# A change to a kernel

A Trainium2 kernel in Tile. Each change is traced through the code before it is run; then its result is given, and at the end why.

## The inputs

From the reference program:

~~~python
D_MODEL = 1024
BATCH = 1
SEQ = 512
DEPTH = 2
A_PATTERNS = ((128, 1), (512, 4), (2048, 16))
A_GROUPS = 3
A_HEADS = 8
A_HEAD_DIM = 64
A_WIDTH = A_HEADS * A_HEAD_DIM
A_BLOCK = 128
M_HEADS = 16
M_Q_LORA = 256
M_KV_LORA = 128
M_NOPE = 64
M_ROPE = 32
M_V = 64
M_WIDTH = M_HEADS * M_V
ROPE_THETA = 10000.0
Q_BLOCK = 128
REL_BUCKETS = 32
REL_MAX_DIST = 2048
N_BIAS_HEADS = A_GROUPS * A_HEADS
EPS = 1e-6
NEG_INF = -1e30
SPLIT_SIZES = (3 * A_GROUPS * A_WIDTH, A_WIDTH, M_Q_LORA, M_KV_LORA, M_ROPE, M_WIDTH, 2 * D_MODEL)
D_IN = sum(SPLIT_SIZES)
SPLIT_IDX = tuple(sum(SPLIT_SIZES[:i + 1]) for i in range(len(SPLIT_SIZES) - 1))
CONV_WIDTH = D_MODEL
CONV_K = 3
POOL_WIDTH = D_MODEL
POOL_GROUPS = 4
POOL_WINDOWS = (2, 4, 8, 16)
N_HEADS = 16
N_KV_HEADS = 4
HEAD_DIM = D_MODEL // N_HEADS
WINDOW = 128
BLOCK = 128
N_BUCKETS = 32
MAX_DISTANCE = 128
N_BRANCHES = 3
D_FF = -(-8 * D_MODEL // (3 * 256)) * 256
NEG_INF_2 = -1e30
Q_WIDTH = N_HEADS * HEAD_DIM
def setup_inputs(seed=0):
    out = dict(first_inputs(seed))
    for name, value in second_inputs(seed + 1).items():
        if name != "x":
            out[name + "_2"] = value
    return out
def setup_inputs(seed=0):
    import zlib
    import numpy as np
    out = dict(_drawn_inputs(seed))
    spreads = {}
    factors = {'b_ada': 8.0,
     'norm_g': 8.0,
     'q_norm_g': 8.0,
     'kv_norm_g': 8.0,
     'final_norm_g': 12.909,
     'pool_scale_2': 15.353,
     'attn_sink_2': 64.0,
     'g_ffn_2': 3.027,
     'g_final_2': 8.057,
     'g_mix_2': 2.85,
     'rel_bias_2': 6.016}
    for name, (base, spread) in spreads.items():
        noise = np.random.default_rng([zlib.crc32(name.encode()), seed]).standard_normal(out[name].shape)
        drawn = base * np.exp(spread * noise) if base else spread * noise
        out[name] = __import__('jax').numpy.asarray(drawn.astype(out[name].dtype))
    for name, factor in factors.items():
        out[name] = (out[name] * factor).astype(out[name].dtype)
    return out
~~~

## The kernel

This version passes the check below. Parts that the changes do not touch are left out, as marked.

~~~python
import numpy as np
import concourse.bacc as bacc
import concourse.bass as bass
import concourse.tile as tile
from concourse import mybir
from concourse.bass_utils import run_bass_kernel_spmd
from concourse.masks import make_identity
F32 = mybir.dt.float32
F32R = mybir.dt.float32r
BF16 = mybir.dt.bfloat16
I32 = mybir.dt.int32
AF = mybir.ActivationFunctionType
ALU = mybir.AluOpType
AX = mybir.AxisListType
P = 128
S = 512
D = 1024
# ... lines 18 to 23 stand in the diff
MH = 16
MLA_SCALE = 96 ** -0.5
O_Z = 3 * AG * AW
O_CQ = O_Z + AW
O_CKV = O_CQ + 256
O_KR = O_CKV + 128
O_MZ = O_KR + 32
O_MG = O_MZ + 1024
B_B, B_C, B_X, B_U, B_Q = 0, 1024, 2048, 3072, 4096
# ... lines 33 to 41 left out
def shape_constants():
# ... lines 43 to 59 left out
    for g, w in enumerate(POOL_W):
        for t in range(w // 2):
            edge[g, t] = w / (t + w // 2)
        for t in range(S - w // 2 + 1, S):
            edge[g, 16 - (S - t)] = w / (S - t + w // 2)
# ... lines 65 to 68 left out
    small = np.ascontiguousarray(np.concatenate([mask, edge, freq, sign], axis=1), np.float32)
    return np.concatenate([hot1, hot2], axis=1), small
class Weight:
# ... lines 72 to 98 stand in the diff
    def __init__(self, nc, tc, ctx, ap):
        self.nc, self.tc, self.ap = nc, tc, ap
        pool = lambda name, bufs=1, **k: ctx.enter_context(tc.tile_pool(name=name, bufs=bufs, **k))
        self.cp = pool("const")
        self.tp = pool("t", self.TS)
        self.rp = pool("raw", self.RAW)
        self.hp = pool("hilo", self.HL)
        self.pp = pool("prob", 4)
        self.sp = pool("small", 6)
        self.bp = pool("bias", 2)
        self.psp = pool("psum", 8, space=bass.MemoryType.PSUM)
        self.dp = pool("dram", 1, space=bass.MemoryType.DRAM)
        self.n = 0
# ... lines 112 to 115 left out
        return self.tp.tile(list(shape), dt, tag="t", name=self.name("t"))
    def ps(self):
        return self.psp.tile([P, S], F32, tag="ps", name=self.name("ps"))
    def small(self, n):
        return self.sp.tile([P, n], F32, tag=f"s{n}", name=self.name("sm"))
    def const(self, shape, dt=F32):
        nm = self.name("c")
        return self.cp.tile(list(shape), dt, tag=nm, name=nm)
    def split(self, y, shift=None):
        nc = self.nc
        hi, lo = self.t(F32R), self.t(F32R)
        if shift is None:
            nc.scalar.copy(hi, y)
            nc.vector.tensor_tensor(lo, y, hi.bitcast(F32), ALU.subtract)
        else:
            nc.scalar.activation(hi, y, AF.Identity, bias=shift)
            nc.vector.scalar_tensor_tensor(lo, y, shift, hi.bitcast(F32), ALU.add, ALU.subtract)
        return hi, lo
    def mm3(self, out, w, x, start, stop):
        mm = self.nc.tensor.matmul
# ... lines 136 to 156 stand in the diff
        for a in range(0, kt, step):
            b = min(kt, a + step)
            def fn(tiles, a=a, b=b):
                if a == 0:
                    box["ps"] = [self.ps() for _ in range(4)]
                (hi, lo), = tiles
                xs = x()
                for i in range(4):
                    ps = box["ps"][i][:, :n]
                    for k in range(a, b):
                        s = slice((k - a) * n, (k - a + 1) * n)
                        xh, xl = xs[i][k]
                        mm = self.nc.tensor.matmul
                        mm(ps, lhsT=xh, rhs=hi[:, s], start=k == 0, stop=False)
                        mm(ps, lhsT=xl, rhs=hi[:, s], start=False, stop=False)
                        mm(ps, lhsT=xh, rhs=lo[:, s], start=False, stop=k == kt - 1)
                    if b == kt:
                        evac(i, ps)
            out.append(Item((b - a) * 4 * 648 * n // 512, fn, [Weight((b - a) * n, lay_out(get, cols, a, b))]))
        return out
    def square_into(self, acc, y):
        nc = self.nc
        if acc is None:
            acc = self.t()
            nc.scalar.activation(acc, y, AF.Square)
            return acc
        sq = self.t()
# ... lines 184 to 194 stand in the diff
        nc.vector.reciprocal(rc, rc)
        nc.vector.tensor_tensor(e, rc, rc, ALU.mult)
        nc.vector.tensor_tensor(e, e, v, ALU.mult)
        nc.vector.tensor_scalar(e, e, -0.5, 1.5, ALU.mult, ALU.add)
        nc.vector.tensor_tensor(rc, rc, e, ALU.mult)
        dg = self.t()
        nc.vector.tensor_tensor(
            dg.rearrange("p (j q) -> p j q", j=4), self.ident.unsqueeze(1).to_broadcast([P, 4, P]),
            rc.unsqueeze(2).to_broadcast([P, 4, P]), ALU.mult)
        out = self.ps()
        nc.tensor.matmul(out, lhsT=self.ones, rhs=dg, start=True, stop=True)
        return out
# ... lines 207 to 214 left out
        self.ones = self.const([P, P])
# ... lines 216 to 218 left out
        self.cols = self.const(list(ap["cols"].shape))
# ... lines 220 to 295 left out
        for h2 in range(2):
# ... lines 297 to 306 left out
        for h2 in range(2):
            nc.gpsimd.dma_start(bt[:, 384 * h2:384 * h2 + 384], self.view(self.rows2, (2 * j + h2) * P * NT2 + 127, [[NT2 - 1, P], [1, 384]]))
        return bt
    def ada_weights(self, l):
# ... lines 311 to 319 left out
        order = list(range(8, 16)) + list(range(8)) + list(range(16, 24))
# ... lines 321 to 328 left out
    def col(self, name, l=None):
        a, n = COLS[name]
        if l is not None:
            n //= DEPTH
            a += l * n
        return self.cols[:, a:a + n]
    def first_layer(self, l):
        nc = self.nc
        st = self.st
        get = lambda name: (lambda inputs: inputs[name][l])
        w_in = get("w_in")
        H = lambda: st["h"]
# ... lines 341 to 347 stand in the diff
            for k in range(KD):
                y = self.normed(xs[k], self.gs[l][:, k:k + 1], r)
                st["h"].append(self.split(y, self.mod[l][:, k:k + 1]))
        head = [Item(2000, norm, [w for w in self.ada[l][:16]])]
        def cq_evac(ps, i):
# ... lines 353 to 355 left out
            st["cqa"] = self.square_into(st.get("cqa"), y)
        def ckv_evac(ps):
# ... lines 358 to 360 left out
            st["cka"] = self.square_into(None, y)
        def kr_evac(ps):
            t1, t2 = self.t(), self.t()
            nc.vector.tensor_tensor(t1[64:96], ps[64:96], self.rope[64:96], ALU.mult)
            nc.vector.tensor_tensor(t2[64:96], ps[96:128], self.rope[96:128], ALU.mult)
# ... lines 366 to 376 stand in the diff
            lat += self.proj(w_in, rng(O_CQ + i * P, P), D, H, lambda ps, i=i: cq_evac(ps, i))
        lat += self.proj(w_in, rng(O_CKV, P), D, H, ckv_evac)
        kr = np.arange(32) + O_KR
        lat += self.proj(w_in, np.concatenate([kr, np.roll(kr, 16)] * 2), D, H, kr_evac)
# ... lines 381 to 385 left out
        vals = []
        for g in range(AG):
            def x(g=g):
                return [[(hi[:, i * P:(i + 1) * P], lo[:, i * P:(i + 1) * P]) if g == 0 else (pv(hi)[:, i, :], pv(lo)[:, i, :])
                         for hi, lo in st["h"]] for i in range(4)]
# ... lines 391 to 402 left out
        def qk(hp):
            out = []
            for g in range(AG):
                for what in range(2):
                    out += self.proj(w_in, rng((what * 3 + g) * AW + hp * P, P), D, H,
                                     lambda ps, what=what, g=g: qk_evac(ps, hp, what, g))
            return out
        def z_evac(ps, key):
            s, y = self.t(), self.t()
            nc.scalar.activation(s, ps, AF.Sigmoid)
            nc.vector.tensor_tensor(y, ps, s, ALU.mult)
            st[key] = y
        SEG = ((0, 256), (256, 384), (384, 512))
        def scores(hp, h2, b):
# ... lines 417 to 431 stand in the diff
                q, k = st["qk", hp, 0, 0], st["qk", hp, 1, 0]
                nc.tensor.matmul(ps[:, lo:256], lhsT=q[rows, b * P:(b + 1) * P], rhs=k[rows, max(b - 1, 0) * P:(b + 1) * P], start=True, stop=True)
                for g in (1, 2):
# ... lines 435 to 441 stand in the diff
                        out=pr[:, s], in0=ps[:, s], in1=st["bias"][:, 512 * h2 + s.start:512 * h2 + s.stop], scale=1.0, scalar=NEG,
                        op0=ALU.add, op1=ALU.max, accum_out=ml[:, 0, g, h2, b:b + 1])
                nc.vector.tensor_scalar(nm[:, :, h2, b], ml[:, 0, :, h2, b], -1.0, None, ALU.mult)
                for g in range(3):
                    s = slice(lo if g == 0 else SEG[g][0], SEG[g][1])
                    nc.scalar.activation(pr[:, s], pr[:, s], AF.Exp, bias=nm[:, g, h2, b:b + 1], accum_out=ml[:, 1, g, h2, b:b + 1])
# ... lines 448 to 454 stand in the diff
                    nc.gpsimd.tensor_copy(uv[:, v, 0], ml[:, v, 0])
                for b in range(4):
                    for p in range(4):
                        nc.gpsimd.tensor_copy(uv[32 * p:32 * p + 32, :, 1:3, :, b], ml[32 * b:32 * b + 32, :, 1:3, :, p])
                m, e = self.small(8), self.small(24)
                mv = m.rearrange("p (h b) -> p h b", h=2)
                ev = e.rearrange("p (g h b) -> p g h b", g=3, h=2)
                nc.vector.tensor_tensor(mv, uv[:, 0, 0], uv[:, 0, 1], ALU.max)
                nc.vector.tensor_tensor(mv, mv, uv[:, 0, 2], ALU.max)
                nc.vector.tensor_tensor(ev, uv[:, 0], mv.unsqueeze(1).to_broadcast([P, 3, 2, 4]), ALU.subtract)
                nc.scalar.activation(e, e, AF.Exp)
                le, s = self.small(24), self.small(8)
                lv = le.rearrange("p (g h b) -> p g h b", g=3, h=2)
                nc.vector.tensor_tensor(lv, uv[:, 1], ev, ALU.mult)
                nc.vector.tensor_tensor(s, le[:, 0:8], le[:, 8:16], ALU.add)
                nc.vector.tensor_tensor(s, s, le[:, 16:24], ALU.add)
                nc.vector.reciprocal(s, s)
                cf = self.small(24)
                nc.vector.tensor_tensor(ev, ev, s.rearrange("p (h b) -> p h b", h=2).unsqueeze(1).to_broadcast([P, 3, 2, 4]), ALU.mult)
                cv = cf.rearrange("p (g h b) -> p g h b", g=3, h=2)
                nc.gpsimd.tensor_copy(cv[:, 0], ev[:, 0])
# ... lines 476 to 487 stand in the diff
                    nc.vector.tensor_scalar(pr[:, s], pr[:, s], cv[:, g, h2, b:b + 1], None, ALU.mult)
                ps = self.ps()
                for c in range(lo, 512, P):
# ... lines 491 to 497 stand in the diff
                if b == 0:
                    st["po"] = self.ps()
                    nc.tensor.matmul(st["po"], lhsT=self.zeros[:, 0:P], rhs=self.zeros, start=True, stop=False)
                po = st["po"]
                todo = [(1, b, 256, None), (2, b, 384, None), (0, b, 128, b)]
                if b:
                    todo.append((0, b - 1, 0, b))
                for n, (g, blk, c, nat) in enumerate(todo):
                    for h2 in range(2):
# ... lines 507 to 513 stand in the diff
                    nc.vector.tensor_tensor(pv(y), po.rearrange("f (p i) -> f p i", p=4), pv(st.pop(("z", hp))), ALU.mult)
                    st["ya", hp] = y
# ... lines 516 to 535 stand in the diff
            hi, lo = st["ckvn"][0]
            return [[(hi[:, i * P:(i + 1) * P], lo[:, i * P:(i + 1) * P])] for i in range(4)]
        def evac(i, ps):
            y = self.t()
            (nc.scalar.copy if i % 2 else nc.vector.tensor_copy)(y, ps)
# ... lines 541 to 548 stand in the diff
        rng = lambda a, n: slice(a, a + n)
        def split_ya(_):
            st["yas"] = [self.split(st.pop(("ya", i))) for i in range(4)]
        def ga_evac(ps):
# ... lines 553 to 555 left out
        def oa_evac(ps, f):
            y = self.t()
            nc.vector.tensor_tensor(y, ps, st.pop("sg"), ALU.mult)
            st["A", f] = y
            if f == 7:
                st.pop("yas")
        out_a = [Item(0, split_ya)]
        for f in range(8):
            out_a += self.proj(w_in, rng(O_MG + f * P, P), D, H, ga_evac)
            out_a += self.proj(get("w_out_a"), rng(f * P, P), 512, lambda: st["yas"], lambda ps, f=f: oa_evac(ps, f))
        def uq_evac(ps, h):
            y, t1, t2 = self.t(), self.t(), self.t()
            nc.scalar.copy(y[0:64], ps[0:64])
            nc.vector.tensor_tensor(t1[64:96], ps[64:96], self.rope[64:96], ALU.mult)
            nc.vector.tensor_tensor(t2[64:96], ps[96:128], self.rope[96:128], ALU.mult)
            nc.gpsimd.tensor_tensor(y[64:96], t1[64:96], t2[64:96], ALU.add)
# ... lines 572 to 575 left out
        def heads(j):
            out = []
            for h in (2 * j, 2 * j + 1):
                rope = np.arange(32) + h * 96 + 64
                cols = np.concatenate([np.arange(64) + h * 96, rope, np.roll(rope, 16)])
                out += self.proj(get("w_uq"), cols, 256, lambda: st["cq"], lambda ps, h=h: uq_evac(ps, h))
            cols = np.concatenate([np.arange(64) + h * P for h in (2 * j, 2 * j + 1)])
            out += self.proj(get("w_ukv"), cols, 128, lambda: st["ckvn"], lambda ps: ukv_evac(ps, j))
            return out
        def mz_evac(ps, j):
            s, y = self.t(), self.t()
            nc.scalar.activation(s, ps, AF.Sigmoid)
            nc.vector.tensor_tensor(y, ps, s, ALU.mult)
            st["mz", j] = y
        SEG = (0, 128, 384, 768, 1280)
        def scores(h, b):
            def fn(_):
                if b == 0:
                    st["p", h] = self.pp.tile([P, 1280], F32, tag="p", name=self.name("p"))
                    st["st", h] = self.small(16)
                pr, sm = st["p", h], st["st", h]
                n = (b + 1) * P
                ps = self.ps()
                nc.tensor.matmul(ps[:, :n], lhsT=st["q", h][0:96, b * P:(b + 1) * P], rhs=self.kh[h % 4][0:96, :n], start=True, stop=True)
                seg = pr[:, SEG[b]:SEG[b + 1]]
                nc.vector.tensor_tensor_reduce(
                    out=seg, in0=ps[:, :n], in1=self.mask[:, 512 - n:512], scale=1.0, scalar=NEG,
                    op0=ALU.add, op1=ALU.max, accum_out=sm[:, b:b + 1])
                nc.vector.tensor_scalar(sm[:, 4 + b:5 + b], sm[:, b:b + 1], -MLA_SCALE, None, ALU.mult)
                nc.scalar.activation(seg, seg, AF.Exp, bias=sm[:, 4 + b:5 + b], scale=MLA_SCALE, accum_out=sm[:, 8 + b:9 + b])
                if b == 3:
                    nc.vector.reciprocal(sm[:, 12:16], sm[:, 8:12])
                    st.pop(("q", h))
            return Item(220 * (b + 1), fn)
        def turn(h, k):
            def fn(_):
                pr, sm = st["p", h], st["st", h]
                if k == 0:
                    for b in range(4):
                        seg = pr[:, SEG[b]:SEG[b + 1]]
                        nc.vector.tensor_scalar(seg, seg, sm[:, 12 + b:13 + b], None, ALU.mult)
                ps = self.ps()
                for b in range(k, 4):
# ... lines 619 to 625 stand in the diff
                if k == 0:
                    st["po"] = self.ps()
                po = st["po"]
# ... lines 629 to 656 stand in the diff
            y = self.t()
            nc.vector.tensor_tensor(y, ps, st.pop("sg"), ALU.mult)
            nc.vector.tensor_tensor(y, y, st.pop(("A", f)), ALU.add)
            st["mg"].append(self.split(y))
# ... lines 661 to 664 left out
        def begin(_):
            st["mg"] = []
        out += [Item(0, split_ym), Item(0, begin)]
# ... lines 668 to 670 left out
        def x_load(_):
            gate = self.mod[l][:, 16:24]
            nc.vector.tensor_tensor(gate, gate, self.col("b_ada", l)[:, 16:24], ALU.add)
            st["xr"] = []
            for k in range(KD):
                x = self.t()
                nc.gpsimd.dma_start(x, st["xd"][:, k * S:(k + 1) * S])
                st["xr"].append(x)
        def wo_evac(ps, f):
            x = st["xr"][f]
            nc.vector.scalar_tensor_tensor(x, ps, self.mod[l][:, 16 + f:17 + f], x, ALU.mult, ALU.add)
            st["acc"] = self.square_into(st.get("acc"), x)
            if l + 1 < DEPTH:
                if f == 0:
                    st["xd"] = self.dp.tile([P, KD * S], F32, name=self.name("xd"))
                nc.gpsimd.dma_start(st["xd"][:, f * S:(f + 1) * S], x)
            if f == 7:
                st["x"] = st.pop("xr")
# ... lines 689 to 699 stand in the diff
            for k in range(KD):
# ... lines 701 to 707 stand in the diff
        w_in = get("w_in_2")
        H = lambda: st["h"]
# ... lines 710 to 716 stand in the diff
                    st["xd"] = self.dp.tile([P, KD * S], F32, name=self.name("xd"))
                    for k, x in enumerate(st.pop("x")):
                        nc.gpsimd.dma_start(st["xd"][:, k * S:(k + 1) * S], x)
            return Item(2000, fn)
# ... lines 721 to 737 left out
        qp = [self.proj(w_in, rng(B_Q + j * P, P), D, H, lambda ps, j=j: q_evac(ps, j)) for j in range(8)]
        head = [norm("g_mix_2")]
# ... lines 740 to 744 left out
        def scores(h, b):
            j, h2 = h // 2, h % 2
            def fn(_):
# ... lines 748 to 756 left out
                pr, sm = st["p", h], st["st", h]
# ... lines 758 to 774 left out
        def turn(h, k):
            def fn(_):
                pr, sm = st["p", h], st["st", h]
                if k == 0:
                    for b in range(4):
                        seg = pr[:, SEG[b]:SEG[b + 1]]
                        nc.vector.tensor_scalar(seg, seg, sm[:, 12 + b:13 + b], None, ALU.mult)
                q0, q1 = max(k - 1, 0), min(k + 2, 4)
                ps = self.ps()
                for b in range(q0, q1):
                    c = SEG[b] + (k - LO[b]) * P
                    nc.tensor.transpose(ps[:, b * P:(b + 1) * P], pr[:, c:c + P], self.ident)
# ... lines 787 to 793 stand in the diff
                if k == 0:
                    st["po"] = self.ps()
                po = st["po"]
# ... lines 797 to 803 stand in the diff
                    st["yt", j] = y
                    st.pop(("p", 2 * j)), st.pop(("p", 2 * j + 1)), st.pop(("q", j))
                    if j == 7:
                        for i in range(4):
                            st.pop(("k", i)), st.pop(("v", i))
            return Item(650, fn)
# ... lines 810 to 813 left out
        def x_evac(ps, f):
# ... lines 815 to 819 left out
            nc.vector.scalar_tensor_tensor(y, u[:, 8:520], w[:, 3 * f + 1:3 * f + 2], y, ALU.mult, ALU.add)
            nc.vector.scalar_tensor_tensor(y, u[:, 9:521], w[:, 3 * f + 2:3 * f + 3], y, ALU.mult, ALU.add)
            st["cv"] = y
        def b_evac(ps, f):
            y = st.pop("cv")
            nc.vector.tensor_tensor(y, ps, y, ALU.mult)
            st["ya", f] = y
        conv = []
        for f in range(8):
# ... lines 829 to 842 stand in the diff
            st["sg"] = s
        def split_y(key, to):
            def fn(_):
                st[to] = [self.split(st.pop((key, i))) for i in range(8)]
            return Item(0, fn)
        def ao_evac(ps, f):
# ... lines 849 to 851 left out
            if f == 7:
                st.pop("yas")
# ... lines 854 to 857 left out
        def u_evac(ps, f):
# ... lines 859 to 863 left out
            while reach < w:
                lo = 2 * reach - 1
# ... lines 866 to 893 left out
        def begin(_):
# ... lines 895 to 927 left out
        for s in range(2):
            for f in range(s * half, (s + 1) * half):
                out += self.proj(get("w_gu_2"), rng(f * P, P), D, H, gate_evac)
                out += self.proj(get("w_gu_2"), rng(DFF + f * P, P), D, H, lambda ps, f=f: up_evac(ps, f))
            for f in range(8):
                out += self.proj(lambda inputs, s=s: inputs["w_down_2"][l][s * half * P:(s + 1) * half * P], rng(f * P, P), half * P,
                                 lambda s=s: [st["g", s * half + k] for k in range(half)],
                                 lambda ps, f=f, s=s: add_evac(ps, f, s == 1), step=6)
            def clear(_, s=s):
                for k in range(half):
                    st.pop(("g", s * half + k))
# ... lines 939 to 971 stand in the diff
        st["x"] = []
        for k in range(KD):
            x = self.t()
            nc.scalar.dma_start(x, self.ap["x"][:, k * S:(k + 1) * S])
            st["x"].append(x)
            st["acc"] = self.square_into(st.get("acc"), x)
    def emit(self, items, chunks):
        nc = self.nc
        order = [w for it in items for w in it.w]
        raw, tiles = {}, {}
        state = {"loaded": 0, "ready": 0, "live": []}
# ... lines 983 to 991 left out
            r = self.rp.tile([P, 1024], F32, tag="raw", name=self.name("raw"))
            nc.sync.dma_start(r[:, :n], self.view(self.ap["w"], off, [[n, P], [1, n]]))
            raw[c] = r
        def ready(n):
# ... lines 996 to 1003 left out
            else:
                hi = self.hp.tile([P, 1024], F32R, tag="hi", name=self.name("hi"))
                lo = self.hp.tile([P, 1024], F32R, tag="lo", name=self.name("lo"))
                nc.scalar.copy(hi[:, :w.n], src)
                nc.vector.tensor_tensor(lo[:, :w.n], src, hi[:, :w.n].bitcast(F32), ALU.subtract)
                tiles[id(w)] = (hi, lo)
        pos = 0
        for it in items:
            need = pos + len(it.w)
            ahead = need
            splits = 0
            while ahead < len(order) and splits < self.AHEAD:
                splits += order[ahead].use is None
                ahead += 1
            while state["ready"] < ahead:
                ready(state["ready"])
# ... lines 1020 to 1028 stand in the diff
                  ("pool_scale_2", 16), ("g_mix_2", 16), ("g_ffn_2", 16), ("g_final_2", 8)):
    COLS[_name] = (_at, _n)
    _at += _n
def columns(inputs):
    out = []
    for name in COLS:
        a = inputs[name]
        if name == "conv_w_2":
            a = a.reshape(DEPTH, 3, KD, P).transpose(3, 0, 2, 1)
# ... lines 1038 to 1041 left out
def kernel(**inputs):
    from contextlib import ExitStack
    inputs = {k: np.asarray(v) for k, v in inputs.items()}
    hot, small = shape_constants()
# ... lines 1046 to 1059 left out
    with tile.TileContext(nc) as tc:
        with tc.manual_schedule(), ExitStack() as ctx:
            k = Kernel(nc, tc, ctx, ap)
            items = k.plan()
# ... lines 1064 to 1087 left out
~~~

## The check

Each version is built for the chip and then run in the instruction-level simulator with its race detector on. The run must end, and the outputs must be finite and agree with the reference within bounds. A version can fail by a data race, a semaphore race, a deadlock, NaN or inf, wrong values, a read of memory that it has not written, or a refusal by the build. The simulator fills memory that was never written with NaN and refuses most reads of bytes that still belong to an earlier tile. Tile gives a tile its slot at its first write; tiles of one tag take their slots in the order in which the code first writes them, while other ready work may be reordered; a deadlock over slots is found when the kernel is built.

## Change 1, to the kernel above

~~~diff
--- before.py
+++ after.py
@@ -18,6 +18,7 @@
 KD = D // P
 DEPTH = 2
 NEG = -1e30
+STOP = None
 EPS = 1e-6
 AG, AH, AD = 3, 8, 64
 AW = AH * AD
@@ -72,27 +73,52 @@
     def __init__(self, n, lay, use=None):
         self.n, self.lay, self.use = n, lay, use
 class Item:
-    def __init__(self, cost, fn, w=()):
-        self.cost, self.fn, self.w = cost, fn, tuple(w)
+    def __init__(self, cost, fn, w=(), after=()):
+        self.cost, self.fn, self.w, self.after = cost, fn, tuple(w), list(after)
+        self.end = None
 def lay_out(get, cols, k0, k1):
     def lay(inputs):
         w = get(inputs)
         w = w[k0 * P:k1 * P][:, cols]
         return w.reshape(k1 - k0, P, -1).transpose(1, 0, 2).reshape(P, -1)
     return lay
-def merge(*lists):
-    lists = [x for x in lists if x]
-    total = [sum(i.cost for i in x) or 1 for x in lists]
-    at, done, out = [0] * len(lists), [0.0] * len(lists), []
-    while True:
-        live = [k for k in range(len(lists)) if at[k] < len(lists[k])]
-        if not live:
-            return out
-        k = min(live, key=lambda k: (done[k] + lists[k][at[k]].cost / 2) / total[k])
-        it = lists[k][at[k]]
-        out.append(it)
-        done[k] += it.cost
-        at[k] += 1
+class Order:
+    def __init__(self):
+        self.items, self.now = [], 0.0
+    def put(self, it):
+        for dep, lag in it.after:
+            assert dep.end is not None
+            self.now = max(self.now, dep.end + lag)
+        self.now += it.cost
+        it.end = self.now
+        self.items.append(it)
+    def add(self, items):
+        for it in items:
+            self.put(it)
+    def weave(self, *streams):
+        streams = [x for x in streams if x]
+        total = [sum(i.cost for i in x) or 1 for x in streams]
+        at, done = [0] * len(streams), [0.0] * len(streams)
+        while True:
+            best = None
+            for k, x in enumerate(streams):
+                if at[k] == len(x):
+                    continue
+                it = x[at[k]]
+                if any(dep.end is None for dep, _ in it.after):
+                    continue
+                wait = max([0.0] + [dep.end + lag - self.now for dep, lag in it.after])
+                key = (wait, (done[k] + it.cost / 2) / total[k])
+                if best is None or key < best[0]:
+                    best = (key, k)
+            if best is None:
+                assert all(at[k] == len(x) for k, x in enumerate(streams))
+                return
+            k = best[1]
+            it = streams[k][at[k]]
+            at[k] += 1
+            done[k] += it.cost
+            self.put(it)
 class Kernel:
     RAW, HL, AHEAD = 4, 3, 2
     TS = 54
@@ -136,21 +162,25 @@
         mm(out, lhsT=w[0], rhs=x[0], start=start, stop=False)
         mm(out, lhsT=w[0], rhs=x[1], start=False, stop=False)
         mm(out, lhsT=w[1], rhs=x[0], start=False, stop=stop)
-    def proj(self, get, cols, K, x, evac, m=P, step=8):
+    def proj(self, get, cols, K, x, evac, m=P, step=8, grain=2):
         kt, out, box = K // P, [], {}
-        cuts = list(range(0, kt, step)) + [kt]
-        for a, b in zip(cuts, cuts[1:]):
-            def fn(tiles, a=a, b=b):
-                if a == 0:
-                    box["ps"] = self.ps()
-                ps, xs = box["ps"], x()
-                (hi, lo), = tiles
-                for k in range(a, b):
-                    s = slice((k - a) * m, (k - a + 1) * m)
-                    self.mm3(ps[:m, :], (hi[:, s], lo[:, s]), xs[k], k == 0, k == kt - 1)
-                if b == kt:
-                    evac(ps)
-            out.append(Item((b - a) * 648, fn, [Weight((b - a) * m, lay_out(get, cols, a, b))]))
+        for a in range(0, kt, step):
+            b = min(kt, a + step)
+            for c in range(a, b, grain):
+                def fn(tiles, a=a, c=c, d=min(b, c + grain)):
+                    if c == 0:
+                        box["ps"] = self.ps()
+                    if c == a:
+                        box["w"], = tiles
+                    ps, xs = box["ps"], x()
+                    hi, lo = box["w"]
+                    for k in range(c, d):
+                        s = slice((k - a) * m, (k - a + 1) * m)
+                        self.mm3(ps[:m, :], (hi[:, s], lo[:, s]), xs[k], k == 0, k == kt - 1)
+                    if d == kt:
+                        evac(ps)
+                w = [Weight((b - a) * m, lay_out(get, cols, a, b))] if c == a else []
+                out.append(Item((min(b, c + grain) - c) * 648, fn, w))
         return out
     def proj_rows(self, get, cols, n, K, x, evac, step):
         kt, out, box = K // P, [], {}
@@ -184,11 +214,13 @@
         nc.scalar.activation(sq, y, AF.Square)
         nc.vector.tensor_tensor(acc, acc, sq, ALU.add)
         return acc
-    def rsqrt_rows(self, acc, n):
-        nc = self.nc
+    def row_sums(self, acc):
         ps = self.ps()
         for j in range(4):
-            nc.tensor.matmul(ps[:, j:j + 1], lhsT=acc[:, j * P:(j + 1) * P], rhs=self.ones[:, 0:1], start=True, stop=True)
+            self.nc.tensor.matmul(ps[:, j:j + 1], lhsT=acc[:, j * P:(j + 1) * P], rhs=self.ones[:, 0:1], start=True, stop=True)
+        return ps
+    def rsqrt_rows(self, ps, n):
+        nc = self.nc
         v, rc, e = self.small(4), self.small(4), self.small(4)
         nc.vector.tensor_scalar(v, ps[:, 0:4], 1.0 / n, EPS, ALU.mult, ALU.add)
         nc.scalar.activation(rc, v, AF.Sqrt)
@@ -341,7 +373,7 @@
         rng = lambda a, n: slice(a, a + n)
         pv = lambda x: x.rearrange("f (i p) -> f p i", p=4)
         def norm(_):
-            r = self.rsqrt_rows(st.pop("acc"), D)
+            r = self.rsqrt_rows(self.row_sums(st.pop("acc")), D)
             self.ada_finish(l)
             xs = st.pop("x")
             st["h"] = []
@@ -366,11 +398,14 @@
             nc.vector.tensor_tensor(self.kh[0][64:96], t1[64:96], t2[64:96], ALU.add)
             for i in range(1, 4):
                 nc.gpsimd.tensor_copy(self.kh[i][64:96], self.kh[0][64:96])
+        def latent_stats(_):
+            st["cqr"] = self.row_sums(st.pop("cqa"))
+            st["ckr"] = self.row_sums(st.pop("cka"))
         def latent_norm(_):
-            r = self.rsqrt_rows(st.pop("cqa"), 256)
+            r = self.rsqrt_rows(st.pop("cqr"), 256)
             g = self.col("q_norm_g", l)
             st["cq"] = [self.split(self.normed(st.pop(f"cq{i}"), g[:, i:i + 1], r)) for i in range(2)]
-            r = self.rsqrt_rows(st.pop("cka"), 128)
+            r = self.rsqrt_rows(st.pop("ckr"), 128)
             st["ckvn"] = [self.split(self.normed(st.pop("ckv"), self.col("kv_norm_g", l), r))]
         lat = []
         for i in range(2):
@@ -417,15 +452,15 @@
             def fn(_):
                 if h2 == 0 and b == 0:
                     st["bias"] = self.load_bias1(hp) if hp == 0 and l == 0 else st.pop("nbias")
-                    st["ml"] = self.small(48)
-                    st["nm"] = self.small(24)
-                    st["pr"] = {}
+                    st["ml", hp] = self.small(48)
+                    st["nm", hp] = self.small(24)
+                    st["pr", hp] = {}
                 if h2 == 1 and b == 3:
                     last = l == DEPTH - 1 and hp == 3
                     if not last:
                         st["nbias"] = self.load_bias1((hp + 1) % 4)
-                ml = st["ml"].rearrange("p (v g h b) -> p v g h b", v=2, g=3, h=2)
-                nm = st["nm"].rearrange("p (g h b) -> p g h b", g=3, h=2)
+                ml = st["ml", hp].rearrange("p (v g h b) -> p v g h b", v=2, g=3, h=2)
+                nm = st["nm", hp].rearrange("p (g h b) -> p g h b", g=3, h=2)
                 rows = slice(64 * h2, 64 * h2 + 64)
                 ps = self.ps()
                 lo = 128 if b == 0 else 0
@@ -435,7 +470,7 @@
                     q, k = st["qk", hp, 0, g], st["qk", hp, 1, g]
                     nc.tensor.matmul(ps[:, SEG[g][0]:SEG[g][1]], lhsT=q[rows, b * P:(b + 1) * P], rhs=k[rows, b * P:(b + 1) * P], start=True, stop=True)
                 pr = self.t()
-                st["pr"][h2, b] = pr
+                st["pr", hp][h2, b] = pr
                 for g in range(3):
                     s = slice(lo if g == 0 else SEG[g][0], SEG[g][1])
                     nc.vector.tensor_tensor_reduce(
@@ -448,7 +483,7 @@
             return Item(870, fn)
         def combine(hp):
             def fn(_):
-                ml = st["ml"].rearrange("p (v g h b) -> p v g h b", v=2, g=3, h=2)
+                ml = st["ml", hp].rearrange("p (v g h b) -> p v g h b", v=2, g=3, h=2)
                 u = self.small(48)
                 uv = u.rearrange("p (v g h b) -> p v g h b", v=2, g=3, h=2)
                 for v in range(2):
@@ -476,12 +511,12 @@
                 for b in range(4):
                     for p in range(4):
                         nc.gpsimd.tensor_copy(cv[32 * b:32 * b + 32, 1:3, :, p], ev[32 * p:32 * p + 32, 1:3, :, b])
-                st["cf"] = cf
+                st["cf", hp] = cf
             return Item(0, fn)
         def turn(hp, h2, b):
             def fn(_):
-                cv = st["cf"].rearrange("p (g h b) -> p g h b", g=3, h=2)
-                pr = st["pr"].pop((h2, b))
+                cv = st["cf", hp].rearrange("p (g h b) -> p g h b", g=3, h=2)
+                pr = st["pr", hp].pop((h2, b))
                 lo = 128 if b == 0 else 0
                 for g in range(3):
                     s = slice(lo if g == 0 else SEG[g][0], SEG[g][1])
@@ -491,7 +526,7 @@
                     nc.tensor.transpose(ps[:, c:c + P], pr[:, c:c + P], self.ident)
                 pt = self.t()
                 (nc.scalar.copy if h2 else nc.vector.tensor_copy)(pt[:, lo:], ps[:, lo:])
-                st["pt", h2] = pt
+                st["pt", h2, b] = pt
             return Item(436, fn)
         def mix(hp, b):
             def fn(_):
@@ -507,7 +542,7 @@
                         rows = slice(64 * h2, 64 * h2 + 64)
                         o = po[rows, b * P:(b + 1) * P] if nat is None else po[rows].rearrange("f (p c) -> f p c", p=4)[:, :, 32 * b:32 * b + 32]
                         h = 2 * hp + h2
-                        nc.tensor.matmul(o, lhsT=st["v"][g, blk][:, h * 64:h * 64 + 64], rhs=st["pt", h2][:, c:c + P],
+                        nc.tensor.matmul(o, lhsT=st["v"][g, blk][:, h * 64:h * 64 + 64], rhs=st["pt", h2, b][:, c:c + P],
                                          start=False, stop=b == 3 and n == len(todo) - 1)
                 if b == 3:
                     y = self.t()
@@ -516,20 +551,39 @@
                     if hp == 3:
                         st["v"] = {}
             return Item(1080, fn)
-        phase2 = []
-        fill = {}
+        add, weave = self.order.add, self.order.weave
+        add(head + lat + vals[:4] + [Item(150, latent_stats)] + vals[4:5] + [Item(2000, latent_norm)] + vals[5:])
+        first = qk(0)
+        add(first)
+        done = {0: first[-1]}
+        fill, sc, tm = [], [], []
         for hp in range(4):
-            fill[hp] = self.proj(w_in, rng(O_Z + hp * P, P), D, H, lambda ps, hp=hp: z_evac(ps, ("z", hp))) + (qk(hp + 1) if hp < 3 else [])
-        for hp in range(4):
-            sc = [scores(hp, h2, b) for b in range(4) for h2 in range(2)]
-            tm = [x for b in range(4) for x in (turn(hp, 0, b), turn(hp, 1, b), mix(hp, b))]
-            f = fill[hp]
-            if hp == 3:
-                f = f + self.mla_values(l, 0)
-            n = len(f)
-            a, c = (2 * n + 6) // 7, (4 * n + 6) // 7
-            phase2 += merge(sc, f[:a]) + [combine(hp)] + f[a:c] + merge(tm, f[c:])
-        return head + lat + vals[:4] + [Item(3000, latent_norm)] + vals[4:] + qk(0) + phase2 + self.first_rest(l)
+            gate = self.proj(w_in, rng(O_Z + hp * P, P), D, H, lambda ps, hp=hp: z_evac(ps, ("z", hp)))
+            fill += gate
+            if hp < 3:
+                fill += qk(hp + 1)
+                done[hp + 1] = fill[-1]
+            s = {(h2, b): scores(hp, h2, b) for b in range(4) for h2 in range(2)}
+            s[0, 0].after.append((done[hp], 2500))
+            c = combine(hp)
+            c.after.append((s[1, 3], 1500))
+            t = {(h2, b): turn(hp, h2, b) for b in range(4) for h2 in range(2)}
+            t[0, 0].after.append((c, 9000))
+            m = [mix(hp, b) for b in range(4)]
+            for b in range(4):
+                m[b].after.append((t[1, b], 2000))
+            m[3].after.append((gate[-1], 2000))
+            if hp:
+                for k in s:
+                    s[k].after.append((prev[k], 0))
+            prev = t
+            sc += list(s.values()) + [c]
+            tm += [t[0, 0], t[1, 0]]
+            for b in range(4):
+                tm += ([t[0, b + 1], t[1, b + 1]] if b < 3 else []) + [m[b]]
+        first = self.mla_values(l, 0)
+        weave(sc, tm, fill + first)
+        self.first_rest(l, first[-1])
     def mla_values(self, l, half):
         st, nc = self.st, self.nc
         def x():
@@ -541,8 +595,9 @@
             st["mv", half, i] = y
         cols = np.concatenate([np.arange(64) + h * P + 64 for h in range(8 * half, 8 * half + 8)])
         return self.proj_rows(lambda inputs: inputs["w_ukv"][l], cols, 512, 128, x, evac, 1)
-    def first_rest(self, l):
+    def first_rest(self, l, mv):
         nc, st = self.nc, self.st
+        add, weave = self.order.add, self.order.weave
         get = lambda name: (lambda inputs: inputs[name][l])
         w_in = get("w_in")
         H = lambda: st["h"]
@@ -619,7 +674,7 @@
                     nc.tensor.transpose(ps[:, b * P:(b + 1) * P], pr[:, SEG[b] + k * P:SEG[b] + (k + 1) * P], self.ident)
                 pt = self.t()
                 (nc.scalar.copy if (h + k) % 2 else nc.vector.tensor_copy)(pt[:, k * P:], ps[:, k * P:])
-                st["pt", h % 2] = pt
+                st["pt", h % 2, k] = pt
             return Item(109 * (4 - k), fn)
         def mix(j, k):
             def fn(_):
@@ -629,28 +684,52 @@
                 for h2 in range(2):
                     h = 2 * j + h2
                     nc.tensor.matmul(po[64 * h2:64 * h2 + 64, k * P:], lhsT=st["mv", h // 8, k][:, (h % 8) * 64:(h % 8) * 64 + 64],
-                                     rhs=st["pt", h2][:, k * P:], start=k == 0, stop=k == 3)
+                                     rhs=st["pt", h2, k][:, k * P:], start=k == 0, stop=k == 3)
                 if k == 3:
                     y = self.t()
                     nc.vector.tensor_tensor(y, po, st.pop(("mz", j)), ALU.mult)
                     st["ym", j] = y
                     st.pop(("p", 2 * j)), st.pop(("p", 2 * j + 1))
             return Item(240 * (4 - k), fn)
-        mz = [self.proj(w_in, rng(O_MZ + j * P, P), D, H, lambda ps, j=j: mz_evac(ps, j)) for j in range(8)]
-        sc = [[scores(h, b) for b in range(4) for h in (2 * j, 2 * j + 1)] for j in range(8)]
-        tm = [[x for k in range(4) for x in (turn(2 * j, k), turn(2 * j + 1, k), mix(j, k))] for j in range(8)]
-        vals1 = self.mla_values(l, 1)
-        n = len(out_a)
-        cuts = [0] + [1 + (n - 1) * (i + 1) // 6 for i in range(6)] + [n, n, n]
-        out = heads(0) + merge(sc[0], out_a[cuts[0]:cuts[1]] + heads(1))
+        begin = heads(0)
+        add(begin)
+        done = {0: begin[-1]}
+        tail = {}
+        fill, sc, tm = heads(1), [], []
+        done[1] = fill[-1]
+        per = -(-len(out_a) // 6)
         for j in range(8):
-            f = out_a[cuts[j + 1]:cuts[j + 2]] + mz[j] if j < 7 else mz[j]
-            if j == 2:
-                f = f + vals1
+            gate = self.proj(w_in, rng(O_MZ + j * P, P), D, H, lambda ps, j=j: mz_evac(ps, j))
+            fill += gate
             if j < 6:
-                f = f + heads(j + 2)
-            att = merge(sc[j + 1] if j < 7 else [], tm[j])
-            out += mz_first(f, mz[j], att)
+                fill += heads(j + 2)
+                done[j + 2] = fill[-1]
+            if j == 1:
+                vals = self.mla_values(l, 1)
+                fill += vals
+            fill += out_a[j * per:(j + 1) * per]
+            s = [scores(h, b) for b in range(4) for h in (2 * j, 2 * j + 1)]
+            s[0].after.append((done[j], 4500))
+            if j > 1:
+                s[0].after.append((tail[j - 2], 0))
+            t = [[turn(h, k) for h in (2 * j, 2 * j + 1)] for k in range(4)]
+            t[0][0].after.append((s[-2], 4000))
+            t[0][1].after.append((s[-1], 4000))
+            m = [mix(j, k) for k in range(4)]
+            for k in range(4):
+                m[k].after.append((t[k][1], 2000))
+            m[0].after.append((mv if j < 4 else vals[-1], 2000))
+            m[3].after.append((gate[-1], 2000))
+            tail[j] = m[3]
+            sc += s
+            tm += t[0]
+            for k in range(4):
+                tm += (t[k + 1] if k < 3 else []) + [m[k]]
+        for j in range(6):
+            first = next(i for i in fill if i is done[j + 2])
+            first.after.append((sc[8 * j + 7], 0))
+        weave(sc, tm, fill)
+        out = []
         def split_ym(_):
             st["yms"] = [self.split(st.pop(("ym", i))) for i in range(8)]
         def ob_evac(ps, f):
@@ -689,11 +768,11 @@
         out += [Item(0, x_load)]
         for f in range(8):
             out += self.proj(get("w_o"), rng(f * P, P), D, lambda: st["mg"], lambda ps, f=f: wo_evac(ps, f))
-        return out
+        add(out)
     def between(self):
         st = self.st
         def fn(_):
-            r = self.rsqrt_rows(st.pop("acc"), D)
+            r = self.rsqrt_rows(self.row_sums(st.pop("acc")), D)
             xs = st.pop("x")
             g = self.col("final_norm_g")
             st["x"] = []
@@ -701,7 +780,7 @@
                 y = self.normed(xs[k], g[:, k:k + 1], r)
                 st["acc"] = self.square_into(st.get("acc"), y)
                 st["x"].append(y)
-        return [Item(2000, fn)]
+        self.order.add([Item(2000, fn)])
     def second_layer(self, l):
         nc, st = self.nc, self.st
         get = lambda name: (lambda inputs: inputs[name][l])
@@ -710,7 +789,7 @@
         rng = lambda a, n: slice(a, a + n)
         def norm(gname):
             def fn(_):
-                r = self.rsqrt_rows(st.pop("acc"), D)
+                r = self.rsqrt_rows(self.row_sums(st.pop("acc")), D)
                 g = self.col(gname, l)
                 st["h"] = [self.split(self.normed(st["x"][k], g[:, k:k + 1], r)) for k in range(KD)]
                 if gname == "g_mix_2":
@@ -787,7 +866,7 @@
                 pt = self.t()
                 s = slice(q0 * P, q1 * P)
                 (nc.scalar.copy if (h + k) % 2 else nc.vector.tensor_copy)(pt[:, s], ps[:, s])
-                st["pt", h % 2] = pt
+                st["pt", h % 2, k] = pt
             return Item(330, fn)
         def mix(j, k):
             def fn(_):
@@ -797,7 +876,7 @@
                 s = slice(max(k - 1, 0) * P, min(k + 2, 4) * P)
                 for h2 in range(2):
                     c = (2 * j + h2) // 4 * 64
-                    nc.tensor.matmul(po[64 * h2:64 * h2 + 64, s], lhsT=st["v", k][:, c:c + 64], rhs=st["pt", h2][:, s], start=k == 0, stop=k == 2)
+                    nc.tensor.matmul(po[64 * h2:64 * h2 + 64, s], lhsT=st["v", k][:, c:c + 64], rhs=st["pt", h2, k][:, s], start=k == 0, stop=k == 2)
                 if k == 2:
                     y = self.t()
                     nc.scalar.copy(y, po)
@@ -829,14 +908,31 @@
             conv += self.proj(w_in, rng(B_C + f * P, P), D, H, c_evac)
             conv += self.proj(w_in, rng(B_X + f * P, P), D, H, lambda ps, f=f: x_evac(ps, f))
             conv += self.proj(w_in, rng(B_B + f * P, P), D, H, lambda ps, f=f: b_evac(ps, f))
-        sc = [[scores(h, b) for b in range(4) for h in (2 * j, 2 * j + 1)] for j in range(8)]
-        tm = [[x for k in (0, 3, 1, 2) for x in (turn(2 * j, k), turn(2 * j + 1, k), mix(j, k))] for j in range(8)]
-        out = head + merge(sc[0], conv[:2])
+        add, weave = self.order.add, self.order.weave
+        add(head)
+        fill, sc, tm = [], [], []
+        tail = {}
         for j in range(8):
-            f = conv[2 + 22 * j // 8:2 + 22 * (j + 1) // 8]
+            fill += conv[len(conv) * j // 8:len(conv) * (j + 1) // 8]
             if j < 6:
-                f = f + qp[j + 2]
-            out += merge(merge(sc[j + 1] if j < 7 else [], tm[j]), f)
+                fill += qp[j + 2]
+            s = [scores(h, b) for b in range(4) for h in (2 * j, 2 * j + 1)]
+            s[0].after.append((qp[j][-1], 2500))
+            if j > 1:
+                s[0].after.append((tail[j - 2], 0))
+            t = {k: [turn(h, k) for h in (2 * j, 2 * j + 1)] for k in range(4)}
+            t[0][0].after.append((s[-2], 4000))
+            t[0][1].after.append((s[-1], 4000))
+            m = {k: mix(j, k) for k in range(4)}
+            for k in range(4):
+                m[k].after.append((t[k][1], 2000))
+            tail[j] = m[2]
+            sc += s
+            tm += t[0]
+            for k, nx in ((0, 3), (3, 1), (1, 2), (2, None)):
+                tm += (t[nx] if nx else []) + [m[k]]
+        weave(sc, tm, fill)
+        out = []
         def sig_evac(ps):
             s = self.t()
             nc.scalar.activation(s, ps, AF.Sigmoid)
@@ -939,33 +1035,48 @@
                 if s == 1:
                     st.pop("h")
             out += [Item(0, clear)]
-        return out
+        add(out)
     def finish(self):
         st, nc = self.st, self.nc
         def fn(_):
-            r = self.rsqrt_rows(st.pop("acc"), D)
+            r = self.rsqrt_rows(self.row_sums(st.pop("acc")), D)
             g = self.col("g_final_2")
             for k in range(KD):
                 y = self.normed(st["x"][k], g[:, k:k + 1], r)
                 nc.sync.dma_start(self.ap["out"][:, k * S:(k + 1) * S], y)
-        return [Item(2000, fn)]
+        self.order.add([Item(2000, fn)])
     def plan(self):
         self.st, self.mod, self.gs, self.ada = {}, {}, {}, {}
+        self.order = Order()
+        items = self.order.items
         for l in range(DEPTH):
             self.ada[l] = self.ada_weights(l)
-        items = self.first_layer(0)
+        self.first_layer(0)
         rest = self.ada[0][16:] + self.ada[1]
-        step = 3
         for n, w in enumerate(rest):
-            it = items[8 + step * n]
+            it = items[30 + 8 * n]
             it.w = it.w + (w,)
-        nxt = self.first_layer(1)
-        nxt[0].w = ()
-        items += nxt
-        items += self.between()
+        if STOP == "a0":
+            return items + self.dump()
+        n = len(items)
+        self.first_layer(1)
+        items[n].w = ()
+        if STOP == "a1":
+            return items + self.dump()
+        self.between()
+        if STOP == "mid":
+            return items + self.dump()
         for l in range(DEPTH):
-            items += self.second_layer(l)
-        return items + self.finish()
+            self.second_layer(l)
+            if STOP == f"b{l}":
+                return items + self.dump()
+        self.finish()
+        return items
+    def dump(self):
+        def fn(_):
+            for k in range(KD):
+                self.nc.sync.dma_start(self.ap["out"][:, k * S:(k + 1) * S], self.st["x"][k])
+        return [Item(0, fn)]
     def start(self):
         nc, st = self.nc, self.st
         st["xd"] = self.ap["x"]
@@ -1020,9 +1131,6 @@
                 state["ready"] += 1
             it.fn([tiles.pop(id(w)) for w in it.w if w.use is None])
             pos = need
-def mz_first(fill, mz, att):
-    rest = [x for x in fill if x not in mz]
-    return merge(att, mz + rest)
 COLS = {}
 _at = 0
 for _name, _n in (("b_ada", 48), ("norm_g", 16), ("q_norm_g", 4), ("kv_norm_g", 2), ("final_norm_g", 8), ("conv_w_2", 48),
~~~

### Trace

**Step 1. The hunks in order.**
- `STOP = None`: a constant.
- `Item` gains `after` and `end`. `merge` becomes `Order` with `put`, `add` and `weave`.
- `proj`: each weight block is used over several items (`grain=2`), with hi/lo held in `box["w"]`. This touches tags `hi`/`lo` (HL = 3) and one `ps` bank.
- `rsqrt_rows` is split into `row_sums` (a PSUM tile) and the rest. `latent_stats` holds `cqr` and `ckr`.
- Layer one: keys `ml`, `nm`, `pr` and `cf` gain `hp`, and `pt` gains `b`. Three streams are woven.
- `first_rest`: new `mv` argument, `pt` keyed by `k`, three streams, and guards on `kh` and `p`.
- `between`, `second_layer`, `finish`: same pattern.
- `plan`: ada weights attach at `items[30 + 8 * n]`; `dump` is added; `mz_first` is removed.

**Step 2. Do the weight tiles outlive their three slots?** At a `c == a` item, `need = pos + 1` and `ahead` runs two splits further, so current plus two are live, which is 3. At grains 2, 3 and 4, `w = []`, `need = pos`, and the same two are ahead; nothing new is split. The next block's item splits a fourth tile, but only after all grains of the first were emitted, because every weighted projection of a weave sits in the single `fill` stream. Three slots suffice.

For `K = 1408` with `step=6`: a=0 gives c=0,2,4. a=6, b=11 gives c=6,8,10, with d=11 calling `evac`. `start` is k==0 and `stop` is k==10. Correct.

**Step 3. Ada attachment.** `rest` holds 8 + 24 = 32 weights, so the highest index is 30 + 8·31 = 278. From the printed lines, the first weave adds 88 gate/qk items, 36 from `sc`, 48 from `tm` and 1 more. With 24 for `qk(0)` this passes 190, and `first_rest` adds over 240. The index exists. The first eight land by item 86, before `x_load`, and the others land before layer 1's norm. `tiles` contains only weights with `use is None`, so `box["w"], = tiles` still gets exactly one. `items[n]` after `n = len(items)` is layer 1's head item, so `w = ()` hits the right one.

**Step 4. Can `weave` stall and trip its assert?** In layer one, scores(hp) needs `done[hp]` from fill and turns(hp-1). Those need combine(hp-1), which needs scores(hp-1). `m[3]` needs its gate from fill, and fill there waits on nothing. No cycle.

In `first_rest`, the last item of `heads(j+2)` waits for `sc[8 * j + 7]`. Scores(j) needs `done[j]` and `tail[j-2]`, and `tail[j-2]` needs gate j-2, which stands in fill before that point. For j=2: heads(4) waits for scores(2), which waits for tail[0], gate 0 and `mv`, all earlier. For j=4: `vals[-1]` is placed in block 1. `per` = ceil(49/6) = 9, and 6·9 = 54 ≥ 49, so all of `out_a` is placed. In layer two, `qp[j]` for j ≥ 2 is in unguarded fill. `qp[0]` and `qp[1]` must be in `head`, whose lines are left out; the old code began scores 0 and 1 without adding them either.

**Step 5. Are persistent buffers overwritten early?** `kh[h % 4]` for pair j+2 reuses pair j's buffers. The writer is `ukv_evac`, the item `done[j + 2]`, and `first.after.append((sc[8 * j + 7], 0))` puts it after the last reader. `p` has 4 slots, two per pair. `s[0].after.append((tail[j - 2], 0))` keeps two pairs live in both layers. `s16` holds at most 4 of 6.

**Step 6. Dictionary keys under overlap.** Scores(1) now start during turns(0). `ml`, `nm`, `pr` and `cf` carry `hp`, so neither side reads the other's. Turn b+1 precedes mix b in `tm`, and `pt` carries `b` or `k`: `st["pt", h2, b]` is written by `turn(hp, h2, b)` and read by `mix(hp, b)`. In layer two the order is t0, t3, m0, t1, m3, t2, m1, m2; each mix follows its own turns, with `start` at k=0 first and `stop` at k=2 last. `po` stays private, since every mix is in one stream. `s24` peaks in combine with `nm`, `cf`, `e` and `le`, below 6.

**Step 7. PSUM banks.** `latent_stats` leaves 2 banks live, and `vals[4:5]` can open 4 more. `rsqrt_rows` takes one for `out`, giving 7, and the second call at most 8. `cqr` is last read before that first `out`, so 8 is not exceeded. In the weaves: one open projection (four banks for `mla_values`), `po`, and one score or turn bank. This fits.

**Step 8. Tag `t`, 54 slots.** `qk` tiles are never popped in the printed lines, and holding 24 would already overflow before the change, so life ends at the last access. Layer one's base is h 16 + v 12 + cq 4 + ckvn 2 = 34. Totals: fill 116640, sc 27840. At the last score of hp=0 (key 0.234), fill has done 21 grains: z0 and four of qk(1). Live: 34 + 6 + 8 + 1 + 4 = 53. For hp=1, 44 grains: 34 + 6 + 8 + 1 + 3 + ya 1 = 53. For hp=2: 52. For hp=3: 52. `s[k].after.append((prev[k], 0))` holds `pr` at 8 while turns overlap.

**Step 9. The same tag in `first_rest`.** Fill is 128952. Around key 0.48 (f=3): h 16, latents 6, mv 8, yas 8, A 3, gates 3, q 4, `sg` and y 2, total 50; up to 4 `pt` makes 54, at the limit. Around uq of heads(7), key 0.87: h 16, latents 6, mv 4, yas 8, A 7, gates and ym 6 = 47, plus q 1, y/t1/t2 3 and `pt` 1, total 52. heads(5) at 0.55 would reach 56 if tm(3) still held four `pt`. Its turns start near 0.52, though, and the short 2000 lags finish it by about 0.545. The fit is tight, but no count exceeds 54.

**Step 10. Values.** Each accumulation keeps its k order and its flags. `row_sums` is the same four matmuls. `STOP` is None, so `dump` never runs.

**Step 11. Weighing.** No cycle, stale key or early overwrite appears. The riskiest new accesses are the `t` allocations in the longer overlap of `first_rest`, where an overrun would be a slot deadlock at build. The `tail[j - 2]` and `prev[k]` dependencies keep the count within 54. The second risk, `kh`, is closed by the `sc[8 * j + 7]` guard. The forecast is a pass, with a slot deadlock as the main alternative.

Verdict before the run: it passes the check (chance of passing: 75 in 100).

### Result

The version deadlocked.

~~~text
DeadlockException: Deadlock detected!
Tile raw841_3983 (needed by I-3984, InstDMACopy from kernel.py::1104) is waiting for a slot of tag 'raw' of pool 'raw' (bufs=4); all of that tag's slots are held by raw761_3670, raw797_3790, raw803_3816, raw810_3860.
Tile hi814_3873 (needed by I-3875, InstTensorCopy from kernel.py::1118) is waiting for a slot of tag 'hi' of pool 'hilo' (bufs=3); all of that tag's slots are held by hi798_3792, hi804_3818, hi811_3862.
If the tiles on a line above must be live at the same time, raise bufs= for their tag or give some of them another tag.
  line 1168, in kernel: with tile.TileContext(nc) as tc:
~~~

## Trying a fix

The message shows `hi814` waiting while `hi798`, `hi804` and `hi811` are live; `raw841` likely waits behind it. Step 2 assumed that one stream keeps projections whole, but `fill += out_a[j * per:(j + 1) * per]` cuts them. `out_a` is one `split_ya`, then four grains plus two grains per f: 49 items, `per` 9. Item 17, the first grain of f=2's `w_out_a`, ends the second slice; `gate` and `heads` come before item 18. Item 7 to 10 is likewise cut at 9. The held block, the gate and two blocks ahead need four `hi` slots against HL = 3. Numbers 3866 to 3872 fit one PSUM tile and six matmuls, that lone grain, just before `hi814_3873`. A repair can cut only between projections; a fourth slot would cost space and leave banks open. `conv` slices are 12 items, three whole projections.

~~~diff
--- before.py
+++ after.py
@@ -699,4 +699,5 @@
         done[1] = fill[-1]
         per = -(-len(out_a) // 6)
+        cuts = [0] + [min(len(out_a), 1 + (per * i - 1) // 6 * 6) for i in range(1, 9)]
         for j in range(8):
             gate = self.proj(w_in, rng(O_MZ + j * P, P), D, H, lambda ps, j=j: mz_evac(ps, j))
@@ -708,5 +709,5 @@
                 vals = self.mla_values(l, 1)
                 fill += vals
-            fill += out_a[j * per:(j + 1) * per]
+            fill += out_a[cuts[j]:cuts[j + 1]]
             s = [scores(h, b) for b in range(4) for h in (2 * j, 2 * j + 1)]
             s[0].after.append((done[j], 4500))
~~~

The cuts become 0, 7, 13, 25, 31, 43 and 49, each at the end of a `w_out_a` projection, so one current block and two ahead fill the three slots and no gate tile `sg` or PSUM bank crosses a block. No cut is later than before, so `A` tiles do not accumulate earlier. The weave shifts slightly, and the 54 slots of tag `t` were counted as nearly full; a deadlock there, hidden until now, is the main risk. Chance of passing: 62 in 100.

The patched version passed the check.

The run confirms that cuts at projection ends remove the deadlock and that the 54 `t` slots suffice; the patched version was not run on a chip. The patch cures the fault for the check and leaves the grains, lags and streams alone. It gives up only the slices of 9 items: blocks now take 7, 6, 12, 6, 12 and 6 items. The run does not test which printed cut stopped the failing build, nor that `raw841` waited behind `hi814`.

## Why change 1 failed

The new `proj` puts the `Weight` on the `c == a` item alone, and `box["w"]` keeps the hi/lo tiles for the later grains. HL = 3 with AHEAD = 2 leaves room for one block in use, so a block's grains must not be separated by an item that makes a further hi/lo pair be split. An ada weight, which has a `use`, takes no slot here. Before the change each of these projections was a single item, so no slice of `out_a` could fall inside a block.

On a chip. The build stops while the instructions are being ordered, so no program exists and nothing reaches a chip.

The trace in hindsight. Step 2 went wrong where it said that a fourth tile is split "only after all grains of the first were emitted, because every weighted projection of a weave sits in the single `fill` stream". One stream fixes the order of its items but does not make a block's grains adjacent in it. Step 4 computed `per` = ceil(49/6) = 9 and used it only to show that all of `out_a` is placed. Laying 9 against the pattern 1 + 6f would have shown a cut at once.

Step 7's "one open projection" fails for the same reason, since the cut block also keeps its `ps` bank open while another projection runs. Step 11 placed the main deadlock risk on tag `t`, whose slots sufficed in the patched version.

To carry over. When a projection is split into several items that share one weight tile, check every place that slices or interleaves item lists for cuts inside a block, and recount the live tiles with the cut block still held.
